# A change to a kernel

A Trainium2 kernel in Tile for eight cores. Each change is traced through the code before it is run; then its result is given, and at the end why.

## The inputs

From the reference program:

~~~python
D_MODEL = 1024
BATCH = 1
SEQ = 128
DEPTH = 2
DEC_BATCH = 1
DEC_SEQ = 128
PAST_LEN = 128
GRID_W = 64
N_HEADS = 4
QK_NOPE = 128
QK_ROPE = 64
V_DIM = 128
Q_LORA = 384
KV_LORA = 256
POOL_W = 512
POOL_GROUPS = 4
POOL_WINDOWS = (2, 4, 8, 16)
POOL_CH = POOL_W // POOL_GROUPS
D_MIX = N_HEADS * V_DIM + POOL_W
D_IN = Q_LORA + KV_LORA + QK_ROPE + POOL_W
D_FF = 2816
N_EXPERTS = 8
TOP_K = 2
D_FF_EXPERT = 3584
N_DENSE = (DEPTH + 1) // 2
N_MOE = DEPTH // 2
ROPE_BASE = 10000.0
EPS = 1e-6
Q_BLOCK = 128
kernel_name = "hymba_mla_pool_prefix_dit_step"
_drawn_inputs = setup_float32
def setup_float32(seed: int = 0) -> dict:
    key = jax.random.key(0)
    ks = iter(jax.random.split(key, 32))
    f32 = jnp.float32
    def nrm(shape, fan_in, mult=1.0):
        return jax.random.normal(next(ks), shape, f32) * (mult * fan_in ** -0.5)
    def gain(shape):
        return 1.0 + 0.02 * jax.random.normal(next(ks), shape, f32)
    return {
        "x_prompt": jax.random.normal(next(ks), (BATCH, SEQ, D_MODEL), f32),
        "x_sample": jax.random.normal(next(ks), (DEC_BATCH, DEC_SEQ, D_MODEL), f32),
        "c": jax.random.normal(next(ks), (DEC_BATCH, D_MODEL), f32),
        "cache_ckv": jax.random.normal(next(ks), (DEC_BATCH, DEPTH, PAST_LEN, KV_LORA), f32),
        "cache_kpe": jax.random.normal(next(ks), (DEC_BATCH, DEPTH, PAST_LEN, QK_ROPE), f32),
        "c_ctx": jax.random.normal(next(ks), (D_MODEL,), f32),
        "norm1_g": gain((DEPTH, D_MODEL)),
        "norm2_g": gain((DEPTH, D_MODEL)),
        "w_ada": nrm((DEPTH, D_MODEL, 6 * D_MODEL), D_MODEL, 0.5),
        "b_ada": 0.02 * jax.random.normal(next(ks), (DEPTH, 6 * D_MODEL), f32),
        "w_in": nrm((DEPTH, D_MODEL, D_IN), D_MODEL),
        "q_norm_g": gain((DEPTH, Q_LORA)),
        "kv_norm_g": gain((DEPTH, KV_LORA)),
        "w_uq": nrm((DEPTH, Q_LORA, N_HEADS * (QK_NOPE + QK_ROPE)), Q_LORA),
        "w_ukv": nrm((DEPTH, KV_LORA, N_HEADS * (QK_NOPE + V_DIM)), KV_LORA),
        "w_pool": nrm((DEPTH, POOL_GROUPS, POOL_CH, POOL_CH), POOL_CH),
        "pool_scale": gain((DEPTH, POOL_W)),
        "w_out": nrm((DEPTH, D_MIX, D_MODEL), D_MIX),
        "ffn_w_gate": nrm((N_DENSE, D_MODEL, D_FF), D_MODEL),
        "ffn_w_up": nrm((N_DENSE, D_MODEL, D_FF), D_MODEL),
        "ffn_w_down": nrm((N_DENSE, D_FF, D_MODEL), D_FF),
        "moe_w_router": nrm((N_MOE, D_MODEL, N_EXPERTS), D_MODEL),
        "moe_w_gate": nrm((N_MOE, N_EXPERTS, D_MODEL, D_FF_EXPERT), D_MODEL),
        "moe_w_up": nrm((N_MOE, N_EXPERTS, D_MODEL, D_FF_EXPERT), D_MODEL),
        "moe_w_down": nrm((N_MOE, N_EXPERTS, D_FF_EXPERT, D_MODEL), D_FF_EXPERT),
        "final_norm_g": gain((D_MODEL,)),
    }
def setup_float32(seed=0):
    import zlib
    import numpy as np
    out = dict(_drawn_inputs(seed))
    spreads = {}
    factors = {'cache_kpe': 3.466,
     'norm1_g': 2.874,
     'norm2_g': 3.145,
     'q_norm_g': 7.433,
     'kv_norm_g': 2.89,
     'pool_scale': 5.742,
     'final_norm_g': 2.796}
    for name, (base, spread) in spreads.items():
        noise = np.random.default_rng([zlib.crc32(name.encode()), seed]).standard_normal(out[name].shape)
        drawn = base * np.exp(spread * noise) if base else spread * noise
        out[name] = __import__('jax').numpy.asarray(drawn.astype(out[name].dtype))
    for name, factor in factors.items():
        out[name] = (out[name] * factor).astype(out[name].dtype)
    return out
def setup_inputs():
    return {k: jnp.asarray(v).astype(jnp.bfloat16) for k, v in setup_float32(0).items()}
~~~

## The kernel

This version passes the check below. Parts that the changes do not touch are left out, as marked.

~~~python
from contextlib import ExitStack
import ml_dtypes
import numpy as np
from concourse import mybir, bass
AF = mybir.ActivationFunctionType
ALU = mybir.AluOpType
AX = mybir.AxisListType
ET = mybir.EngineType
BF = mybir.dt.bfloat16
F32 = mybir.dt.float32
G = [list(range(8))]
EPS = 1e-6
# ... lines 13 to 22 stand in the diff
    ar = (tok // 64).astype(np.float32)[:, None] * fr
    ac = (tok % 64).astype(np.float32)[:, None] * fr
    ang = np.concatenate([ar, ar, ac, ac], axis=-1)
    cos, sin = np.cos(ang).T, np.sin(ang).T
    sgn = np.ones((64, 1), np.float32)
    sgn[0:16] = -1
    sgn[32:48] = -1
    i = np.arange(128)
    j = np.arange(8)
    for r in range(8):
        s, g = r // 4, r % 4
        if s == 0:
            t[r, 0:64, E_CS:E_CS + 128] = 1.0
        else:
            t[r, 0:64, E_CS:E_CS + 128] = cos
            t[r, 64:128, E_CS:E_CS + 128] = sin * sgn
        w = (2, 4, 8, 16)[g]
        lo, hi = np.maximum(i - w // 2, 0), np.minimum(i + w // 2, 128)
        cnt = (hi - lo).astype(np.float32)
        t[r, :, E_INV:E_INV + 128] = 1.0 / cnt
# ... lines 43 to 60 stand in the diff
                          axis=1).astype(ml_dtypes.bfloat16)
def input_shard_spec():
    h = ("core_b", "hbm")
    a = ("core_a", "core_b", "hbm")
    return {
# ... lines 66 to 68 left out
        "ffn_w_gate": (None, None, a), "ffn_w_up": (None, None, a),
        "ffn_w_down": (None, a, None),
        "moe_w_gate": (None, a, None, None), "moe_w_up": (None, a, None, None),
        "moe_w_down": (None, a, None, None), "moe_w_router": (None, a, None),
    }
def kernel(tc, ins, outs):
    nc = tc.nc
# ... lines 76 to 86 stand in the diff
    ctx = ExitStack()
    with ctx:
        P = ctx.enter_context(tc.sbuf_pool(name="p", bufs=1))
# ... lines 90 to 94 left out
        PS = p1.enter_context(tc.psum_pool(name="ps", bufs=2))
        ctx.enter_context(tc.manual_schedule(engines={ET.PE, ET.Activation, ET.DVE, ET.Pool, ET.SP}))
        def T(shape, dt, name):
            return P.tile(list(shape), dt, name=name)
# ... lines 99 to 101 left out
        def ps(dt=F32, w=512):
            return PSp[0].tile([128, w], dt, name="s")
        def slot():
            return RG.tile([128, 6144], BF, name="slot")
        def cut(t, off, a, b):
            return t[:, off:off + a * b].rearrange("p (a b) -> p a b", a=a)
        pidS = nc.sync.partition_id()
        pidV = V.partition_id()
        sV = (pidV >> 2).with_bounds(min_val=0, max_val=1)
        pid4 = pidS & 3
        vta = T([16, 128], BF, "vta")
        nc.sync.dma_start(out=vta[0:8, :], in_=ins["c_ctx"][:].rearrange("(k p) -> k p", p=128))
        nc.sync.dma_start(out=vta[8:16, :], in_=ins["c"][0].rearrange("(k p) -> k p", p=128))
        t16 = T([128, 384], BF, "t16")
        t16d = nc.inline_tensor(_table16())
        S.dma_start(out=t16[:], in_=t16d[:, :])
        vt1 = T([112, 128], BF, "vt1")
        slots = [slot() for _ in range(7)]
        small = slots[6]
        wadaA0 = cut(slots[0], 0, 8, 256)
        wadaB0 = cut(slots[0], 2048, 8, 512)
        wada1 = cut(slots[4], 0, 8, 768)
        adas = [ins["w_ada"][l].rearrange("(k p) c -> p k c", p=128) for l in range(2)]
        load(wadaA0, adas[0][:, :, bass.ds(pidS * 256, 256)])
# ... lines 126 to 136 stand in the diff
        GP.dma_start(out=vtb[18:20, :], in_=ins["pool_scale"][:, :])
        GP.dma_start(out=vtb[20:36, :], in_=ins["norm2_g"].rearrange("l (k p) -> (l k) p", p=128))
        GP.dma_start(out=vtb[0:8, :], in_=ins["final_norm_g"][:].rearrange("(k p) -> k p", p=128))
        W = [{} for _ in range(2)]
        def load_in(l):
            w = W[l]
            src = ins["w_in"][l].rearrange("(k p) c -> p k c", p=128)
# ... lines 144 to 152 stand in the diff
            w = W[l]
            w["uq"] = cut(small, 3072 + 576 * l, 3, 192)
            load(w["uq"], ins["w_uq"][l].rearrange("(k p) c -> p k c", p=128))
            w["ukv"] = cut(small, 4224 + 512 * l, 2, 256)
            load(w["ukv"], ins["w_ukv"][l].rearrange("(k p) c -> p k c", p=128))
            w["cckv"] = small[:, 5248 + 256 * l:5504 + 256 * l]
            load(w["cckv"], ins["cache_ckv"][0, l])
            w["ckpe"] = T([128, 2, 64], BF, f"ckpe{l}")
            load(w["ckpe"][:, 0, :], ins["cache_kpe"][0, l])
            w["pool"] = small[:, 5760 + 128 * l:5888 + 128 * l]
            load(w["pool"], ins["w_pool"][l, 0])
        def load_out(l):
            w = W[l]
            w["out"] = cut(small, 2048, 8, 128) if l else cut(slots[3], 5120, 8, 128)
            load(w["out"], ins["w_out"][l].rearrange("(k p) c -> p k c", p=128))
        wfg = cut(slots[2], 0, 8, 352)
        wfu = cut(slots[2], 2816, 8, 352)
# ... lines 170 to 210 stand in the diff
        K1024, K384, K256, KL2, KL16, K0 = [kc[:, i:i + 1] for i in range(6)]
        wsrc = T([128, 512], BF, "wsrc")
        V.memset(wsrc[:], 0.5)
        ones = T([128, 128], BF, "ones")
        V.memset(ones[:], 1.0)
# ... lines 216 to 224 left out
        for t_ in sgs + us:
            GP.memset(t_[:], 0.0)
        yT = T([128, 8, C], BF, "yT")
        GP.memset(yT[:], 0.0)
        iota = T([128, C], F32, "iota")
        GP.iota(iota[:], [[1, C]], base=0, channel_multiplier=0, allow_small_or_imprecise_dtypes=True)
        ident, ff, up = t16[:, 0:128], t16[:, 128:256], t16[:, 256:384]
        CS = tab[:, E_CS:E_CS + 128]
        def warm(n):
            for i in range(n):
                PE.matmul(WPS[:], lhsT=wsrc[:, 0:128], rhs=wsrc[:], start=True, stop=True)
        lnt = [0]
        def rpow(dst, src, bias, e, post=K0):
            n = dst.shape[0]
            tmp = WK.tile([128, 256], F32, name="lntmp")
            t_ = tmp[0:n, 0:dst.shape[1]]
            S.activation(t_, src, AF.Ln, bias=bias[0:n])
            S.activation(dst, t_, AF.Exp, bias=post[0:n], scale=e)
        def ag(dst, src, pat, kind="repeat"):
            with tc.collective(replica_groups=G, shared_outs=list(dst), sems=len(dst)) as cc:
                incs = []
                for d, s_, p_, sem in zip(dst, src, pat, cc.sems):
# ... lines 247 to 249 left out
                    incs.append(cc.remote_dma_broadcast_einops(d, s_, remote_sem=sem, **kw))
                for d, i_, sem in zip(dst, incs, cc.sems):
                    cc.wait_inc(sem, i_, acquire=[d])
# ... lines 253 to 256 left out
        S.preload_act_table_set("silu_and_others")
        warm(4)
        cond = T([128, 2, 8], BF, "cond")
        tp = ps(BF)
        PE.transpose(tp[:, 0:16], vta[:], ident[0:16, 0:16])
        S.activation(cond[:], tp[:, 0:16], AF.Silu)
        S.preload_act_table_set("natural_log_exp_and_others")
        warm(4)
        v1T = T([128, 112], F32, "v1T")
        tp = ps(BF)
        PE.transpose(tp[:, 0:112], vt1[:], ident[0:112, 0:112])
        V.tensor_copy(v1T[:], tp[:, 0:112])
        def ada_mm(w, nb, dst):
            p = ps()
            for b in range(nb):
# ... lines 272 to 274 left out
            V.tensor_copy(dst, p[:, 0:2 * nb])
        def add_bias(l, raw, b0, n):
            return V.tensor_tensor(mod[l][:, b0:b0 + n, :], raw.rearrange("p r (b c) -> p (r b) c", c=2),
                            v1T[:, 48 * l + b0:48 * l + b0 + n].unsqueeze(2).to_broadcast([128, n, 2]), ALU.add)
        stA = T([128, 4], F32, "stA")
        rvA = T([128, 8, 4], F32, "rvA")
        ada_mm(wadaA0, 2, stA[:])
# ... lines 282 to 288 stand in the diff
            for k in range(4 * h_, 4 * h_ + 4):
                for s in range(2):
                    PE.matmul((ACB if h_ else ACA)[:, (k % 4) * 128:(k % 4 + 1) * 128], lhsT=xin[:, s, k * 128:(k + 1) * 128], rhs=idA[:, s, :],
                              start=(s == 0), stop=(s == 1))
            hv = (ACB if h_ else ACA)[:].rearrange("p (a b) -> p a b", a=4)
            V.tensor_copy(xT[:, 4 * h_:4 * h_ + 4, :], hv)
            S.activation(sqx[:, 4 * h_:4 * h_ + 4, :], hv, AF.Square)
        xown = T([128, 2, 128], BF, "xown")
        V.tensor_copy(xown[:], xin[:, :, bass.ds(pidV * 128, 128)])
        nps = ps()
        for k in range(8):
            PE.matmul(nps[:, 0:128], lhsT=ones[:], rhs=sqx[:, k, :], start=(k == 0), stop=(k == 7))
        Rb0 = T([128, 128], BF, "Rb0")
        rpow(Rb0[:], nps[:, 0:128], K1024, -0.5)
        tp = ps(BF)
        for s in range(2):
            PE.transpose(tp[:, s * 128:(s + 1) * 128], xown[:, s, :], ident)
        xres = T([128, 2, 128], F32, "xA")
        V.tensor_copy(xres[:], tp[:, 0:256])
        xn = T([128, 8, 128], BF, "o1")
        V.tensor_tensor(xn[:], xT[:], Rb0[:].unsqueeze(1).to_broadcast([128, 8, 128]), ALU.mult)
        vbT = T([128, 36], F32, "vbT")
        tp = ps(BF)
        PE.transpose(tp[:, 0:36], vtb[:], ident[0:36, 0:36])
        V.tensor_copy(vbT[:], tp[:, 0:36])
        n1 = [v1T[:, 96 + 8 * l:104 + 8 * l] for l in range(2)]
        n2 = [vbT[:, 20 + 8 * l:28 + 8 * l] for l in range(2)]
        fg = vbT[:, 0:8]
        qg = [vbT[:, 8 + 3 * l:11 + 3 * l] for l in range(2)]
# ... lines 318 to 330 stand in the diff
        def perm(dst, src):
            d = dst.rearrange("p k (a b c) -> p k a b c", a=2, b=2)
            s_ = src.rearrange("p k (a b c) -> p k a b c", a=2, b=2)
# ... lines 334 to 336 left out
        def prep_small(l):
            w = W[l]
            uq = T([128, 3, 256], BF, f"uqs{l}")
            for k in range(3):
                V.tensor_scalar(uq[:, k, 0:192], w["uq"][:, k, :], qg[l][:, k:k + 1], None, ALU.mult)
            perm(uq[:, :, 192:256], uq[:, :, 128:192])
            w["uqs"] = uq
            ukv = T([128, 2, 256], BF, f"ukvs{l}")
            for k in range(2):
                V.tensor_scalar(ukv[:, k, 0:128], w["ukv"][:, k, 0:128], kg[l][:, k:k + 1], None, ALU.mult)
                V.tensor_scalar(ukv[:, k, 128:256], w["ukv"][:, k, 128:256], kg[l][:, k:k + 1], float(np.sqrt(192.0)), ALU.mult, ALU.mult)
            w["ukvs"] = ukv
            kT = T([128, 256], BF, f"kT{l}")
            kk = T([128, 256], BF, f"kk{l}")
            v = T([128, 2, 128], BF, f"v{l}")
            cT = T([128, 2, 128], BF, "m_ccT")
            V.tensor_copy(w["ckpe"][:, 1, :], w["ckpe"][:, 0, :])
            tp = ps(BF)
            for j in range(2):
                PE.transpose(tp[:, j * 128:(j + 1) * 128], w["cckv"][:, j * 128:(j + 1) * 128], ident)
            PE.transpose(tp[:, 256:384], w["ckpe"][:].rearrange("p a b -> p (a b)"), ident)
            V.tensor_copy(cT[:], tp[:, 0:256])
            V.tensor_copy(kk[:, 128:256], tp[:, 256:384])
            p = ps()
            for j in range(2):
                PE.matmul(p[:, 0:128], lhsT=w["ukv"][:, j, 0:128], rhs=cT[:, j, :], start=(j == 0), stop=(j == 1))
            for j in range(2):
                PE.matmul(p[:, 128:256], lhsT=cT[:, j, :], rhs=w["ukv"][:, j, 128:256], start=(j == 0), stop=(j == 1))
            V.tensor_copy(kT[:, 128:256], p[:, 0:128])
            V.tensor_copy(v[:, 1, :], p[:, 128:256])
            w["kT"], w["kk"], w["v"] = kT, kk, v
        def prep_kr(l):
            w = W[l]
            kr = T([128, 8, 128], BF, f"kr{l}")
# ... lines 371 to 379 stand in the diff
            V.scalar_tensor_tensor(t[:], mod[l][:, b0:b0 + 8, :], 1.0, g.unsqueeze(2).to_broadcast([128, 8, 2]), ALU.add, ALU.mult)
            return t
        gs1 = scale32(0, n1[0], 8, "gs1_0")
        gs1o = T([128, 8], F32, "gs1o")
        V.tensor_scalar(gs1o[:], gs1[:, :, bass.ds(sV, 1)].rearrange("p k a -> p (k a)"), 32.0, None, ALU.mult)
        sh1o = T([128, 8], F32, "sh1o")
        V.tensor_copy(sh1o[:], mod[0][:, 0:8, bass.ds(sV, 1)].rearrange("p k a -> p (k a)"))
        H0 = T([128, 8, 128], BF, "H")
        for k in range(8):
            if k % 3 == 2:
# ... lines 390 to 395 stand in the diff
            PR = {"kr": ACA[:, 0:128], 3: ACA[:, 128:256], 4: ACA[:, 256:384],
                  0: ACB[:, 0:128], 1: ACB[:, 128:256], 2: q2t[:, 0:128]}
            def proj(b):
                o = PR[b]
                for k in range(8):
                    lw = w["kr"][:, k, :] if b == "kr" else w["in"][:, k, b * 128:(b + 1) * 128]
                    PE.matmul(o, lhsT=lw, rhs=H[:, k, :], start=(k == 0), stop=(k == 7 and st is None))
                if st is not None:
                    c0 = 640 if b == "kr" else b * 128
                    PE.matmul(o, lhsT=st["brow"][0:1, c0:c0 + 128], rhs=st["rinv"], start=False, stop=True)
# ... lines 406 to 412 left out
            proj("kr")
            V.tensor_copy(cT[:, 3:5, :], kv)
            S.activation(sq[:, 3:5, :], kv, AF.Square)
            V.tensor_tensor(ks[:], PR["kr"], CS if st is None else st["CSR"], ALU.mult)
# ... lines 417 to 420 left out
            sp_ = ps()
            for k in range(2):
                PE.matmul(sp_[:, 0:128], lhsT=ones[:], rhs=sq[:, 3 + k, :], start=(k == 0), stop=(k == 1 and st is None))
# ... lines 424 to 436 left out
            V.tensor_tensor(w["kT"][:, 0:128], kp[:, 0:128], rkv[:], ALU.mult)
# ... lines 438 to 446 left out
            V.tensor_tensor(qr[:], qp[:, 128:256], CS, ALU.mult)
            for k in range(3):
                PE.matmul(sp_[:, 128:129], lhsT=sq[:, k, :], rhs=ones[:, 0:1], start=(k == 0), stop=(k == 2))
# ... lines 450 to 452 left out
            rpow(rs[:], sp_[:, 128:130], K384 if st is None else st["lnb"], -0.5, KL2)
            sc = pg()
# ... lines 455 to 460 stand in the diff
            pe_ = T([128, 256], BF, "m_pexp")
            S.activation(pe_[:], sc[:, 0:256], AF.Exp, bias=mx[:, 1:2], scale=rs[:, 0:1], accum_out=mx[:, 2:3])
            S.activation(w["v"][:, 0, :], kp[:, 128:256], AF.Copy, scale=rs[:, 1:2])
# ... lines 464 to 469 stand in the diff
            else:
                V.tensor_scalar(u[:], u_[:, 0:128], st["rtok"], None, ALU.mult)
            rz = T([128, 1], F32, "m_rz")
            V.reciprocal(rz[:], mx[:, 2:3])
            pn = T([128, 256], BF, "m_pn")
            V.tensor_scalar(pn[:], pe_[:], rz[:, 0:1], None, ALU.mult)
            PE.matmul(u_[:, 128:256], lhsT=u[:], rhs=band[:], start=True, stop=True)
            pt = ps(BF)
            for j in range(2):
                PE.transpose(pt[:, j * 128:(j + 1) * 128], pn[:, j * 128:(j + 1) * 128], ident)
# ... lines 480 to 485 left out
            V.tensor_tensor(pl[:], u_[:, 128:256], tab[:, E_INV:E_INV + 128], ALU.mult)
            mix = T([128, 2, 128], BF, "m_mix")
# ... lines 488 to 494 stand in the diff
            for k in range(2):
                V.scalar_tensor_tensor(cn[:, k, :], rkv[:], kg[l][:, k:k + 1], cT[:, 3 + k, :], ALU.mult, ALU.mult)
            tp = ps(BF)
            for k in range(2):
                PE.transpose(tp[:, k * 128:(k + 1) * 128], cn[:, k, :], ident)
            PE.transpose(tp[:, 256:320], w["kk"][0:64, 0:128], ident[0:64, 0:64])
            oc = T([128, 320], BF, f"oc{l}")
            V.tensor_copy(oc[:], tp[:, 0:320])
# ... lines 503 to 514 left out
        def own_pair(src, name):
            t = T([128, 2], F32, name)
            V.tensor_copy(t[:], src.rearrange("p a c -> p (a c)"))
            return t
        def prep_fold(name, g, gs_src, base, scale):
            gs = T([128, 2], F32, name + "gs")
            V.tensor_scalar(gs[:], gs_src, scale, None, ALU.mult)
            gg = T([128, 2], F32, name + "gg")
            V.tensor_tensor(gg[:], gs[:], g[:], ALU.mult)
            return gs, gg
        def fold_base(gs, base):
            xg_ = T([128, 2, 128], F32, "xgs")
            for s in range(2):
                GP.tensor_scalar(xg_[:, s, :], base[:, s, :], gs[:, s:s + 1], None, ALU.mult)
            return xg_
        def residual(dst, yp, base, g):
            for s in range(2):
                V.scalar_tensor_tensor(dst[:, s, :], yp[:, s * 128:(s + 1) * 128], g[:, s:s + 1], base[:, s, :], ALU.mult, ALU.add)
        def stat_row(x):
            sq = T([128, 256], BF, "srsq")
            S.activation(sq[:], x[:].rearrange("p a b -> p (a b)"), AF.Square)
            p = ps()
            PE.matmul(p[0:1, 0:256], lhsT=ones[:, 0:1], rhs=sq[:], start=True, stop=True)
# ... lines 538 to 543 left out
        def mid0():
            ada_mm(wadaB0, 4, stB[:])
# ... lines 546 to 556 stand in the diff
            gs2 = scale32(0, n2[0], 32, "gs2_0")
            cx["g2"] = own_pair(mod[0][:, bass.ds(pidV + 40, 1), :], "g2o0")
# ... lines 559 to 565 stand in the diff
        x1 = T([128, 2, 128], F32, "x1")
        residual(x1, yp, xres, cx["g1"])
        row = stat_row(x1)
# ... lines 569 to 575 stand in the diff
        PE.matmul(p[:, 0:256], lhsT=onesf[:], rhs=RA[:], start=True, stop=True)
        Rb = T([128, 256], F32, "Rb2")
# ... lines 578 to 580 left out
        V.tensor_tensor(rinv[:], rt[:], ind[:].rearrange("p a b -> p (a b)"), ALU.mult)
        rpow(Rb[:], p[:, 0:256], K1024, -0.5)
        S.preload_act_table_set("silu_and_others")
# ... lines 584 to 594 stand in the diff
            V.tensor_tensor(gm[0:fn], gp[0:fn, 0:256], Rb[0:fn], ALU.mult)
            S.activation(gm[0:fn], gm[0:fn], AF.Silu)
            V.tensor_tensor(um[0:fn], upp[0:fn, 0:256], Rb[0:fn], ALU.mult)
            V.tensor_tensor(hid[0:fn, fi, :], gm[0:fn], um[0:fn], ALU.mult)
# ... lines 599 to 601 left out
        for dp in range(4):
            t_ = pg()
            for d in range(2):
                for fi, (f0, fn) in enumerate(FB):
                    PE.matmul(t_[:, d * 256:(d + 1) * 256], lhsT=wfd[0:fn, fi, (2 * dp + d) * 128:(2 * dp + d + 1) * 128],
                              rhs=hid[0:fn, fi, :], start=(fi == 0), stop=(fi == 2))
            (V.tensor_copy if dp % 2 else S.copy)(fp[:, 2 * dp:2 * dp + 2, :], t_[:].rearrange("p (a b) -> p a b", a=2))
        S.preload_act_table_set("natural_log_exp_and_others")
# ... lines 610 to 613 left out
        g1ob = own_pair(mod[1][:, bass.ds(pidV + 16, 1), :], "g1o1")
        gs2b = scale32(1, n2[1], 32, "gs2_1")
        g2ob = own_pair(mod[1][:, bass.ds(pidV + 40, 1), :], "g2o1")
        sh2o = own_pair(mod[1][:, bass.ds(pidV + 24, 1), :], "sh2o")
        f1 = prep_fold("f1", cx["g2"], gs1b[:, bass.ds(pidV, 1), :].rearrange("p a c -> p (a c)"), x1, 32.0)
        f2 = prep_fold("f2", g1ob, gs2b[:, bass.ds(pidV, 1), :].rearrange("p a c -> p (a c)"), None, 32.0)
        fgo = T([128, 2], F32, "fgo")
        V.tensor_scalar(fgo[:], fg[:, bass.ds(pidV, 1)].to_broadcast([128, 2]), 32.0, None, ALU.mult)
        f3g = T([128, 2], F32, "f3g")
        V.tensor_tensor(f3g[:], fgo[:], g2ob[:], ALU.mult)
        xg1 = fold_base(f1[0], x1)
        prep_kr(1)
# ... lines 626 to 635 stand in the diff
                b = PE.matmul(p[:, 0:256], lhsT=ident, rhs=t[:, r, :], start=(r == 0), stop=(r == 7))
                if f is not None and r == 0:
# ... lines 638 to 643 left out
        V.tensor_copy(Yd[:].rearrange("p (s h) t -> p s h t", s=2), Y[:].unsqueeze(2).to_broadcast([128, 2, 4, 128]))
        x2 = T([128, 2, 128], F32, "xA")
        residual(x2, yp, x1, cx["g2"])
        row = stat_row(x2)
# ... lines 648 to 661 stand in the diff
        window(PE.matmul(p[:, 0:128], lhsT=onesf[:], rhs=RAo[:], start=True, stop=True), win5)
        PE.matmul(p[:, 128:129], lhsT=RAo[:], rhs=onesf[:, 0:1], start=True, stop=True)
# ... lines 664 to 668 left out
        V.tensor_scalar(eprow[:], p[0:1, 0:128], 1024 * EPS, 256 * EPS / 1024, ALU.add, ALU.mult)
        lnb = T([128, 1], F32, "lnb")
        V.tensor_scalar(lnb[:], p[:, 128:129], 1024 * EPS, 384 * EPS / 1024, ALU.add, ALU.mult)
        CSR = T([128, 128], F32, "CSR")
        V.tensor_tensor(CSR[:], R1[:, 0:128], CS, ALU.mult)
        st = dict(brow=brow, rinv=rinv1[:], CSR=CSR[:], rtok=R1[:, 128:129], eprow=eprow[:], lnb=lnb[:])
        wrf = T([128, 8], F32, "wrf")
        sh2r = T([128, 8, 128], BF, "sh2r")
        GP.memset(sh2r[:], 0.0)
# ... lines 678 to 684 stand in the diff
            V.tensor_tensor(sh2b[:, :, 0:1], mod[1][:, 24:32, 0:1], mod[1][:, 24:32, 1:2], ALU.subtract)
            V.tensor_copy(sh2b[:, :, 32:33], mod[1][:, 24:32, 1:2])
            cx["xg2"] = fold_base(f2[0], x2)
            tp = ps(BF, 1024)
# ... lines 689 to 695 stand in the diff
        lgp = ps()
        PE.matmul(lgp[0:8, 256:258], lhsT=wrf[:], rhs=sh2o[:], start=True, stop=True)
# ... lines 698 to 702 left out
        tp = ps()
        for s in range(2):
            PE.transpose(tp[:, s * 128:(s + 1) * 128], Yh[:, s, :], identf[:])
        row = stat_row(x1b)
        Yt = T([128, 2, 128], BF, "Y")
        V.tensor_copy(Yt[:], tp[:, 0:256].rearrange("p (a b) -> p a b", a=2))
        YTA = T([128, 8, 256], BF, "YA")
        RA = T([8, 256], F32, "RA")
# ... lines 711 to 717 stand in the diff
        for s in range(2):
            b = PE.matmul(p[:, s * 8:s * 8 + 8], lhsT=LA[:, s * 128:(s + 1) * 128], rhs=selb32[0:64], start=True, stop=True)
        for s in range(2):
            PE.matmul(p[:, 32 + s:33 + s], lhsT=RA[:, s * 128:(s + 1) * 128], rhs=onesf[:, 0:1], start=True, stop=True)
# ... lines 722 to 731 stand in the diff
                V.scalar_tensor_tensor(lg[:, i, s, :], p[:, s * 8:s * 8 + 8], rt6[:, s:s + 1], lb[:, i, s, :], ALU.mult, ALU.add)
        mo = T([128, 2, 2], F32, "mo")
        V.tensor_reduce(mo[:], lg[:], AX.X, ALU.max)
# ... lines 735 to 741 stand in the diff
        for j in range(2):
            PE.matmul(p[:, 2:3], lhsT=ones[:], rhs=selb[:, j:j + 1], start=(j == 0), stop=(j == 1))
        PE.matmul(p[:, 3:4], lhsT=ones[:], rhs=selb[:, 0:1], start=True, stop=True)
        PE.matmul(p[:, 0:1], lhsT=up, rhs=selb[:, 0:1], start=True, stop=True)
        PE.matmul(p[:, 1:2], lhsT=up, rhs=selb[:, 1:2], start=True, stop=False)
        PE.matmul(p[:, 1:2], lhsT=ones[:], rhs=selb[:, 0:1], start=False, stop=True)
# ... lines 748 to 751 left out
        V.tensor_scalar(off[:], selb[:], -1e4, 1e4, ALU.mult, ALU.add)
        V.tensor_copy(n0[:], p[0:1, 3:4])
        pos = T([128, 2], F32, "pos")
        V.tensor_tensor(pos[:], off[:], p[:, 0:2], ALU.add)
        Sr = T([128, 2, C], BF, "Sr")
        Sb = T([128, 2, C], BF, "Sb")
        for s in range(2):
            V.tensor_scalar(Sr[:, s, :], iota[:], pos[:, s:s + 1], rt6[:, s:s + 1], ALU.is_equal, ALU.mult)
        V.tensor_scalar(si[0:1, :], iota[0:1, :], n0[:, 0:1], None, ALU.is_lt)
# ... lines 761 to 770 stand in the diff
            r0, r1 = e.shape_register(4), e.shape_register(5)
            e.move_shape([r0, r1], [[(1, n_)], [(1, n_), (C, 4)]])
            regs[nm] = (r0, r1)
        p1.close()
        PY = ctx.enter_context(tc.psum_pool(name="py", bufs=1, reuse_waits="tile"))
# ... lines 776 to 780 left out
        for k in range(8):
            for s in range(2):
                PE.matmul(dyn(YAC[:, k, :], "pe"), lhsT=YTA[:, k, s * 128:(s + 1) * 128], rhs=dyn(Sr[:, s, :], "pe"), start=(s == 0), stop=False)
            PE.matmul(dyn(YAC[:, k, :], "pe"), lhsT=sh2r[:, k, :], rhs=dyn(si[:], "pe"), start=False, stop=True)
            if k == 3:
# ... lines 786 to 796 stand in the diff
            tp = ps(BF)
            for j in range(2):
                for s in range(2):
                    PE.transpose(tp[:, j * 256 + s * 128:j * 256 + (s + 1) * 128], Sb[:, s, j * 128:(j + 1) * 128], ident)
            V.tensor_copy(ST[:], tp[:, 0:512].rearrange("p (a b) -> p a b", a=2))
            p = ps()
            for j in range(2):
                for s in range(2):
                    PE.matmul(p[:, j:j + 1], lhsT=Sb[:, s, j * 128:(j + 1) * 128], rhs=gtb[:, s:s + 1], start=(s == 0), stop=(s == 1))
            V.tensor_copy(gsl[:], p[:, 0:2])
        hs = {}
        def down(fi):
            hh, wd = hs.pop(fi)
            for d in range(8):
                PE.matmul(dyn(YAC[:, d, :], "pe"), lhsT=wd[:, d * 128:(d + 1) * 128], rhs=dyn(hh[:], "pe"),
                          start=(fi == 0 and d % 2 == 0), stop=(fi == 2 * NCH - 1), skip_group_check=True)
        for ci in range(NCH):
            wg, wu, wd = chunks[ci]
            for b in range(2):
                fi = 2 * ci + b
                t_ = pg()
                for h_, w_ in ((0, wg), (1, wu)):
                    for k in range(8):
                        PE.matmul(dyn(t_[:, h_ * C:(h_ + 1) * C], "pe"), lhsT=w_[:, k, b * 128:(b + 1) * 128],
                                  rhs=dyn(xg[:, k, :], "pe"), start=(k == 0), stop=(k == 7))
                sg, uu = sgs[fi % 2], us[fi % 2]
                S.activation(dyn(sg[:], "act"), dyn(t_[:, 0:C], "act"), AF.Silu)
# ... lines 824 to 850 left out
        for dp in range(4):
            t_ = pg()
# ... lines 853 to 862 left out
        tp = pg(BF)
# ... lines 864 to 885 left out
        S.dma_start(out=outs[0][0], in_=o[:].rearrange("p a b -> p (a b)"))
# ... lines 887 to 889 left out
~~~

## The check

Each version is built for the chip and then run in the instruction-level simulator with its race detector on. The run must end, and the outputs must be finite and agree with the reference within bounds. A version can fail by a data race, a semaphore race, a deadlock, NaN or inf, wrong values, a read of memory that it has not written, or a refusal by the build. The simulator fills memory that was never written with NaN and refuses most reads of bytes that still belong to an earlier tile. Tile gives a tile its slot at its first write; tiles of one tag take their slots in the order in which the code first writes them, while other ready work may be reordered; a deadlock over slots is found when the kernel is built.

## Change 1, to the kernel above

~~~diff
--- before.py
+++ after.py
@@ -13,10 +13,13 @@
 C = 256
 NCH = 14
 NSLOT = 8
-(E_CS, E_INV, E_BAND, E_SEL, E_OH, E_NEG, E_OWN, E_TB, E_SC, E_END) = (
-    0, 128, 256, 384, 392, 400, 408, 416, 424, 432)
+HEAD = 0.95e6
+TRICKLE = 0.55e6
+(E_CS, E_INV, E_BAND, E_END) = (0, 128, 256, 384)
+(E_SEL, E_OH, E_NEG, E_OWN, E_TB, E_SC, F_END) = (0, 8, 16, 24, 32, 40, 48)
 def _table():
     t = np.zeros((8, 128, E_END), np.float32)
+    f = np.zeros((8, 128, F_END), np.float32)
     half = 32
     tok = np.arange(128)
     fr = 10000.0 ** (-np.arange(0, half, 2, dtype=np.float32) / half)
@@ -43,18 +46,18 @@
         b = ((i[:, None] >= lo) & (i[:, None] < hi)).astype(np.float32)
         b[i, i] -= cnt
         t[r, :, E_BAND:E_BAND + 128] = b
-        t[r, :, E_SEL:E_SEL + 8] = (i[:, None] % 8 == j[None, :])
-        t[r, :, E_OH + r] = 1.0
-        t[r, :, E_NEG + r] = -1e30
-        t[r, :, E_OWN:E_OWN + 8] = -1e30
-        t[r, :, E_OWN + r] = 0.0
-        t[r, :, E_TB:E_TB + 8] = np.where(j < r, 0.0, np.float32(1.2e-38))
-        t[r, :, E_SC + 0] = float(s == 0)
-        t[r, :, E_SC + 1] = float(s == 1)
-        t[r, 0, E_SC + 2] = 1.0
-        t[r, 1, E_SC + 3] = 1.0
-        t[r, 0, E_SC + 4] = -1e30 if s == 0 else 0.0
-    return t
+        f[r, :, E_SEL:E_SEL + 8] = (i[:, None] % 8 == j[None, :])
+        f[r, :, E_OH + r] = 1.0
+        f[r, :, E_NEG + r] = -1e30
+        f[r, :, E_OWN:E_OWN + 8] = -1e30
+        f[r, :, E_OWN + r] = 0.0
+        f[r, :, E_TB:E_TB + 8] = np.where(j < r, 0.0, np.float32(1.2e-38))
+        f[r, :, E_SC + 0] = float(s == 0)
+        f[r, :, E_SC + 1] = float(s == 1)
+        f[r, 0, E_SC + 2] = 1.0
+        f[r, 1, E_SC + 3] = 1.0
+        f[r, 0, E_SC + 4] = -1e30 if s == 0 else 0.0
+    return t, f
 def _table16():
     i = np.arange(128)
     return np.concatenate([np.eye(128), i[:, None] % 64 == i[None, :] % 64, i[:, None] < i[None, :]],
@@ -76,11 +79,23 @@
     V, S, GP, PE = nc.vector, nc.scalar, nc.gpsimd, nc.tensor
     SYNC = mybir.DependencyInfo(mybir.DependencyClass.Sync, mybir.DependencyReason.DATA)
     FB = [(0, 128), (128, 128), (256, 96)]
-    def load(out, in_):
+    def load(out, in_, limit=None):
         b = nc.sync.dma_start(out=out, in_=in_)
         if gate[0] is not None:
             tc.add_manual_dep(b.ins, gate[0], SYNC, reason="load window")
+        n = 2
+        for d in out.shape:
+            n *= d
+        if limit is not None:
+            tot = n
+            for name, nb in reversed(recent):
+                tot += nb
+                if tot > limit:
+                    tc.add_manual_dep(b.ins, name, SYNC, reason="bounded queue")
+                    break
+        recent.append((b.ins.name, n))
     gate = [None]
+    recent = []
     def window(b, f):
         gate[0] = b.ins.name
         f()
@@ -126,11 +141,14 @@
         S.dma_start(out=vt1[0:96, :], in_=ins["b_ada"].rearrange("l (k p) -> (l k) p", p=128))
         S.dma_start(out=vt1[96:112, :], in_=ins["norm1_g"].rearrange("l (k p) -> (l k) p", p=128))
         tab = T([128, E_END], F32, "tab")
-        tabd = nc.inline_tensor(_table())
-        nc.sync.dma_start(out=tab[:], in_=tabd[bass.ds(pidS, 1), :, :].rearrange("a p f -> p (a f)"))
+        fl = T([128, F_END], F32, "fl")
+        big_table, small_table = _table()
+        tabd = nc.inline_tensor(big_table)
+        fld = nc.inline_tensor(small_table)
+        nc.sync.dma_start(out=fl[:], in_=fld[bass.ds(pidS, 1), :, :].rearrange("a p f -> p (a f)"))
         xin = cut(slots[3], 3072, 2, 1024)
-        load(xin[:, 0, :], ins["x_prompt"][0])
-        load(xin[:, 1, :], ins["x_sample"][0])
+        load(xin[:, 0, :], ins["x_prompt"][0], HEAD)
+        load(xin[:, 1, :], ins["x_sample"][0], HEAD)
         vtb = T([36, 128], BF, "vtb")
         GP.dma_start(out=vtb[8:14, :], in_=ins["q_norm_g"].rearrange("l (k p) -> (l k) p", p=128))
         GP.dma_start(out=vtb[14:18, :], in_=ins["kv_norm_g"].rearrange("l (k p) -> (l k) p", p=128))
@@ -144,9 +162,13 @@
             st_ = slots[5 if l else 1]
             w["in"] = cut(st_, 0, 8, 640)
             w["kpe"] = cut(st_, 5120, 8, 64)
-            load(w["kpe"], src[:, :, 640:704])
-            load(w["in"][:, 0:4, :], src[:, 0:4, 0:640])
-            load(w["in"][:, 4:8, :], src[:, 4:8, 0:640])
+            lim = None if l else HEAD
+            load(w["kpe"], src[:, :, 640:704], lim)
+            for h_ in range(4):
+                load(w["in"][:, 2 * h_:2 * h_ + 2, :], src[:, 2 * h_:2 * h_ + 2, 0:640], lim)
+        def load_u(l):
+            w = W[l]
+            src = ins["w_in"][l].rearrange("(k p) c -> p k c", p=128)
             w["u"] = cut(small, 1024 * l, 8, 128)
             load(w["u"], src[:, :, bass.ds(pid4 * 128 + 704, 128)])
         def load_small(l):
@@ -170,41 +192,65 @@
         wfd = cut(slots[3], 0, 3, 1024)
         wr = T([128, 8], BF, "wr")
         load_in(0)
-        load_small(0)
+        def moe_pieces():
+            for ci in range(NCH):
+                t = slot()
+                wg, wu, wd = cut(t, 0, 8, 256), cut(t, 2048, 8, 256), cut(t, 4096, 2, 1024)
+                chunks.append((wg, wu, wd))
+                f0 = ci * 256
+                for d_, nm in ((wg, "moe_w_gate"), (wu, "moe_w_up")):
+                    src = ins[nm][0, 0].rearrange("(k p) f -> p k f", p=128)
+                    for h_ in range(2):
+                        yield d_[:, 4 * h_:4 * h_ + 4, :], src[:, 4 * h_:4 * h_ + 4, f0:f0 + 256]
+                src = ins["moe_w_down"][0, 0, f0:f0 + 256].rearrange("(k p) c -> p k c", p=128)
+                for h_ in range(2):
+                    yield wd[:, h_:h_ + 1, :], src[:, h_:h_ + 1, :]
+        chunks = []
+        pieces = moe_pieces()
+        def moe_load(n, limit=None):
+            for _ in range(n):
+                nxt = next(pieces, None)
+                if nxt is None:
+                    return
+                load(nxt[0], nxt[1], limit)
         def win1():
+            load_small(0)
+            load_u(0)
+            nc.sync.dma_start(out=tab[:], in_=tabd[bass.ds(pidS, 1), :, :].rearrange("a p f -> p (a f)"))
             for h_ in range(2):
                 load(wadaB0[:, 4 * h_:4 * h_ + 4], adas[0][:, 4 * h_:4 * h_ + 4, bass.ds(pidS * 512 + 2048, 512)])
             load_out(0)
-            load(wfg, ins["ffn_w_gate"][0].rearrange("(k p) c -> p k c", p=128))
-            load(wfu, ins["ffn_w_up"][0].rearrange("(k p) c -> p k c", p=128))
+            fgs = ins["ffn_w_gate"][0].rearrange("(k p) c -> p k c", p=128)
+            fus = ins["ffn_w_up"][0].rearrange("(k p) c -> p k c", p=128)
+            for h_ in range(2):
+                load(wfg[:, 4 * h_:4 * h_ + 4], fgs[:, 4 * h_:4 * h_ + 4])
+            for h_ in range(4):
+                load(wfu[:, 2 * h_:2 * h_ + 2], fus[:, 2 * h_:2 * h_ + 2], TRICKLE)
         def win2():
-            load(wfd[:, 0:2, :], ins["ffn_w_down"][0, 0:256].rearrange("(k p) c -> p k c", p=128))
-            load(wfd[0:96, 2, :], ins["ffn_w_down"][0, 256:352])
+            for i_ in range(2):
+                load(wfd[:, i_, :], ins["ffn_w_down"][0, i_ * 128:(i_ + 1) * 128])
+            load(wfd[0:96, 2, :], ins["ffn_w_down"][0, 256:352], TRICKLE)
+            moe_load(2, TRICKLE)
         def win3():
             for h_ in range(4):
                 load(wada1[:, 2 * h_:2 * h_ + 2], adas[1][:, 2 * h_:2 * h_ + 2, bass.ds(pidS * 768, 768)])
+            load_small(1)
             load_in(1)
+            load_u(1)
+            moe_load(2, TRICKLE)
         def win4():
-            load_small(1)
-        def win5():
             load_out(1)
             load(wr[:], ins["moe_w_router"][0])
-            chunks.append(load_chunk(0))
-            chunks.append(load_chunk(1))
+            moe_load(1)
+            moe_load(2, TRICKLE)
+        def win5():
+            moe_load(9)
+            moe_load(3, TRICKLE)
         def win6():
-            pass
+            moe_load(2)
+            moe_load(3, TRICKLE)
         def win7():
-            for ci in range(2, NCH):
-                chunks.append(load_chunk(ci))
-        chunks = []
-        def load_chunk(ci):
-            t = slot()
-            wg, wu, wd = cut(t, 0, 8, 256), cut(t, 2048, 8, 256), cut(t, 4096, 2, 1024)
-            f0 = ci * 256
-            load(wg, ins["moe_w_gate"][0, 0].rearrange("(k p) f -> p k f", p=128)[:, :, f0:f0 + 256])
-            load(wu, ins["moe_w_up"][0, 0].rearrange("(k p) f -> p k f", p=128)[:, :, f0:f0 + 256])
-            load(wd, ins["moe_w_down"][0, 0, f0:f0 + 256].rearrange("(k p) c -> p k c", p=128))
-            return wg, wu, wd
+            moe_load(100)
         kc = T([128, 8], F32, "kc")
         for i, v_ in enumerate([1024 * EPS, 384 * EPS, 256 * EPS, 0.5 * float(np.log(2.0)), float(np.log(16.0)), 0.0]):
             V.memset(kc[:, i:i + 1], v_)
@@ -282,7 +328,7 @@
         ag([rvA[:]], [stA[:]], [AGP])
         idA = T([128, 2, 128], BF, "idA")
         for s in range(2):
-            V.tensor_scalar(idA[:, s, :], ident, tab[:, E_SC + s:E_SC + s + 1], None, ALU.mult)
+            V.tensor_scalar(idA[:, s, :], ident, fl[:, E_SC + s:E_SC + s + 1], None, ALU.mult)
         xT = T([128, 8, 128], BF, "o0")
         sqx = T([128, 8, 128], BF, "xsc")
         for h_ in range(2):
@@ -318,13 +364,12 @@
         kg = [vbT[:, 14 + 2 * l:16 + 2 * l] for l in range(2)]
         psc = [vbT[:, 18 + l:19 + l] for l in range(2)]
         band = T([128, 128], BF, "band")
-        V.tensor_copy(band[:], tab[:, E_BAND:E_BAND + 128])
         mrow = T([1, 256], BF, "mrow")
         V.memset(mrow[:], 0.0)
-        V.tensor_scalar(mrow[0:1, 128:256], ones[0:1, :], tab[0:1, E_SC + 4:E_SC + 5], None, ALU.mult)
+        V.tensor_scalar(mrow[0:1, 128:256], ones[0:1, :], fl[0:1, E_SC + 4:E_SC + 5], None, ALU.mult)
         ind = T([2, 2, 128], F32, "ind")
         for s in range(2):
-            V.tensor_copy(ind[:, s, :], tab[0:2, E_SC + 2 + s:E_SC + 3 + s].to_broadcast([2, 128]))
+            V.tensor_copy(ind[:, s, :], fl[0:2, E_SC + 2 + s:E_SC + 3 + s].to_broadcast([2, 128]))
         si = T([128, C], BF, "si")
         GP.memset(si[:], 0.0)
         GP.memset(si[32:33, :], 1.0)
@@ -371,9 +416,8 @@
             V.tensor_copy(kr[:, :, 0:64], w["kpe"])
             perm(kr[:, :, 64:128], w["kpe"])
             w["kr"] = kr
-        prep_small(0)
         prep_kr(0)
-        warm(4)
+        warm(5)
         window(add_bias(0, rvA[:], 0, 16), win1)
         def scale32(l, g, b0, name):
             t = T([128, 8, 2], F32, name)
@@ -390,6 +434,7 @@
                 S.activation(H0[:, k, :], xn[:, k, :], AF.Identity, bias=sh1o[:, k:k + 1], scale=gs1o[:, k:k + 1])
             else:
                 V.tensor_scalar(H0[:, k, :], xn[:, k, :], gs1o[:, k:k + 1], sh1o[:, k:k + 1], ALU.mult, ALU.add)
+        prep_small(0)
         def mixer(l, H, st, mid, wait_work):
             w = W[l]
             q2t = pg()
@@ -455,6 +500,8 @@
             PE.matmul(sc[:, 0:256], lhsT=ones[0:1, :], rhs=mrow[:], start=True, stop=False)
             PE.matmul(sc[:, 0:256], lhsT=qn[:], rhs=w["kT"][:], start=False, stop=False)
             PE.matmul(sc[:, 0:256], lhsT=qr[:], rhs=w["kk"][:], start=False, stop=True)
+            if l == 0:
+                GP.tensor_copy(band[:], tab[:, E_BAND:E_BAND + 128])
             mx = T([128, 3], F32, "m_mx")
             V.tensor_reduce(mx[:, 0:1], sc[:, 0:256], AX.X, ALU.max)
             V.tensor_scalar(mx[:, 1:2], mx[:, 0:1], rs[:, 0:1], -1.0, ALU.mult, ALU.mult)
@@ -464,6 +511,7 @@
             u_ = ps()
             for k in range(8):
                 PE.matmul(u_[:, 0:128], lhsT=H[:, k, :], rhs=w["u"][:, k, :], start=(k == 0), stop=(k == 7))
+            mid()
             u = T([128, 128], BF, "m_u")
             if st is None:
                 V.tensor_copy(u[:], u_[:, 0:128])
@@ -488,7 +536,6 @@
             S.copy(mix[:, 0, :], op[:, 0:128])
             PE.matmul(op[:, 128:256], lhsT=w["pool"], rhs=pl[:], start=True, stop=True)
             V.tensor_scalar(mix[:, 1, :], op[:, 128:256], psc[l], None, ALU.mult)
-            mid()
             mixa = T([128, 8, 256], BF, "m_mixa")
             ag([mixa[:]], [mix[:].rearrange("p a b -> p (a b)")], [AGP])
             cn = T([128, 2, 128], BF, "m_cn")
@@ -546,11 +593,26 @@
             ag([rvB[:]], [stB[:]], [AGP])
         sh2c = T([128, 8, 2], BF, "sh2c")
         fb = T([2, 2, 352], BF, "fb")
-        def ffn_bias(i_, wf):
+        def bias_rows(dst, blocks, sh, n):
             p = ps()
-            for k in range(8):
-                PE.matmul(p[0:2, 0:352], lhsT=sh2c[:, k, :], rhs=wf[:, k, :], start=(k == 0), stop=(k == 7))
-            V.tensor_copy(fb[:, i_, :], p[0:2, 0:352])
+            for i_, (lw, c0, cn) in enumerate(blocks):
+                for k in range(8):
+                    PE.matmul(p[0:cn, n * i_:n * i_ + n], lhsT=lw(k), rhs=sh(k), start=(k == 0), stop=(k == 7))
+            t = T([128, 32], BF, "brt")
+            V.memset(t[:], 0.0)
+            nb = len(blocks)
+            V.tensor_copy(t[:, 0:n * nb], p[:, 0:n * nb])
+            tp = ps(BF, 1024)
+            for i_, (lw, c0, cn) in enumerate(blocks):
+                PE.transpose(tp[0:n, c0:c0 + cn], t[0:cn, n * i_:n * i_ + n], ident[0:cn, 0:cn])
+            tot = blocks[-1][1] + blocks[-1][2]
+            V.tensor_copy(dst, tp[0:n, 0:tot])
+        def ffn_bias():
+            blocks = []
+            for j, wf in enumerate((wfg, wfu)):
+                for f0, fn in FB:
+                    blocks.append((lambda k, wf=wf, f0=f0, fn=fn: wf[:, k, f0:f0 + fn], 352 * j + f0, fn))
+            bias_rows(fb[:].rearrange("p a b -> p (a b)"), blocks, lambda k: sh2c[:, k, :], 2)
         def wait0():
             add_bias(0, rvB[:], 16, 32)
             cx["g1"] = own_pair(mod[0][:, bass.ds(pidV + 16, 1), :], "g1o0")
@@ -559,7 +621,7 @@
             cx["f"] = prep_fold("f0", cx["g1"], gs2[:, bass.ds(pidV, 1), :].rearrange("p a c -> p (a c)"), xres, 32.0)
             cx["xg"] = fold_base(cx["f"][0], xres)
             V.tensor_copy(sh2c[:], mod[0][:, 24:32, :])
-            ffn_bias(0, wfg)
+            warm(2)
         yp = mixer(0, H0, None, mid0, wait0)
         Y = T([128, 2, 128], BF, "Y")
         residual(Y, yp, cx["xg"], cx["f"][1])
@@ -569,7 +631,7 @@
         YA = T([128, 8, 256], BF, "YA")
         RA = T([8, 256], F32, "RA")
         ag([YA[:], RA[:]], [Y[:].rearrange("p a b -> p (a b)"), row[:]], [AGP, ROWS])
-        ffn_bias(1, wfu)
+        ffn_bias()
         st1 = T([128, 12], F32, "st1")
         rv1 = T([128, 8, 12], F32, "rv1")
         p = ps()
@@ -584,11 +646,13 @@
         hid = T([128, 3, 256], BF, "hid")
         for fi, (f0, fn) in enumerate(FB):
             gp, upp = pg(), pg()
-            for (t_, wf, bi) in ((gp, wfg, 0), (upp, wfu, 1)):
+            both = ((gp, wfg, 0), (upp, wfu, 1))
+            for (t_, wf, bi) in both:
                 for k in range(8):
                     b = PE.matmul(t_[0:fn, 0:256], lhsT=wf[:, k, f0:f0 + fn], rhs=YA[:, k, :], start=(k == 0), stop=False)
                     if fi == 0 and bi == 0 and k == 0:
                         window(b, win3)
+            for (t_, wf, bi) in both:
                 PE.matmul(t_[0:fn, 0:256], lhsT=fb[:, bi, f0:f0 + fn], rhs=rinv[:], start=False, stop=True)
             gm = WK.tile([128, 256], F32, name="gm")
             um = WK.tile([128, 256], F32, name="um")
@@ -626,10 +690,10 @@
         sh1b = T([128, 8], BF, "sh1b")
         V.tensor_copy(sh1b[:], mod[1][:, 0:8, bass.ds(sV, 1)].rearrange("p k a -> p (k a)"))
         brow = T([1, 768], BF, "brow")
-        p = ps()
-        for k in range(8):
-            PE.matmul(p[0:1, 0:512], lhsT=sh1b[:, k:k + 1], rhs=W[1]["in"][:, k, 0:512], start=(k == 0), stop=(k == 7))
-        V.tensor_copy(brow[:, 0:512], p[0:1, 0:512])
+        blocks = [(lambda k, c=c: W[1]["in"][:, k, c * 128:(c + 1) * 128], c * 128, 128) for c in range(5)]
+        blocks.append((lambda k: W[1]["kr"][:, k, :], 640, 128))
+        bias_rows(brow[:], blocks, lambda k: sh1b[:, k:k + 1], 1)
+        prep_small(1)
         def sum8(t, f=None):
             p = pg()
             for r in range(8):
@@ -648,14 +712,7 @@
         H1 = T([128, 8, 128], BF, "H")
         RA = T([8, 256], F32, "RA")
         ag([H1[:], RA[:]], [Yd[:], row[:]], [A2A, ROWS])
-        p = ps()
-        for k in range(8):
-            PE.matmul(p[0:1, 0:128], lhsT=sh1b[:, k:k + 1], rhs=W[1]["in"][:, k, 512:640], start=(k == 0), stop=(k == 7))
-        for k in range(8):
-            PE.matmul(p[0:1, 128:256], lhsT=sh1b[:, k:k + 1], rhs=W[1]["kr"][:, k, :], start=(k == 0), stop=(k == 7))
-        V.tensor_copy(brow[:, 512:768], p[0:1, 0:256])
-        prep_small(1)
-        warm(2)
+        warm(3)
         RAo = T([8, 128], F32, "RAo")
         V.tensor_copy(RAo[:], RA[:, bass.ds(sV * 128, 128)])
         p = ps()
@@ -678,7 +735,7 @@
         sh2b = T([128, 8, 64], BF, "sh2b")
         GP.memset(sh2b[:], 0.0)
         identf = T([128, 128], F32, "identf")
-        selb32 = tab[:, E_SEL:E_SEL + 8]
+        selb32 = fl[:, E_SEL:E_SEL + 8]
         def wait1():
             V.tensor_copy(wrf[:], wr[:])
             V.tensor_copy(identf[:], ident)
@@ -689,7 +746,7 @@
             for k in range(8):
                 PE.transpose(tp[0:64, k * 128:(k + 1) * 128], sh2b[:, k, :], ident)
             V.tensor_copy(sh2r[0:64], tp[0:64, 0:1024].rearrange("p (a b) -> p a b", a=8))
-            warm(6)
+            warm(2)
         yp = mixer(1, H1, st, lambda: None, wait1)
         Yh = T([128, 2, 128], F32, "Yh")
         residual(Yh, yp, cx["xg2"], f2[1])
@@ -711,7 +768,7 @@
         LA = T([64, 258], F32, "LA")
         ag([LA[:], RA[:], YTA[:]], [lgs[:], row[:], Yt[:].rearrange("p a b -> p (a b)")], [ROWS, ROWS, AGP])
         xg3 = fold_base(fgo, x1b)
-        warm(8)
+        warm(4)
         p = ps()
         for s in range(2):
             PE.matmul(p[:, 16 + s * 8:24 + s * 8], lhsT=LA[:, 256 + s:257 + s].to_broadcast([64, 128]), rhs=selb32[0:64], start=True, stop=True)
@@ -722,10 +779,11 @@
         window(b, win7)
         rt6 = T([128, 2], F32, "rt6")
         rpow(rt6[:], p[:, 32:34], K1024, -0.5)
+        S.preload_act_table_set("silu_and_others")
         lb = T([128, 2, 2, 8], F32, "lb")
         lbp = p[:, 16:32].rearrange("p (s e) -> p s e", s=2)
         for i, o_ in enumerate((E_NEG, E_OWN)):
-            V.tensor_tensor(lb[:, i], lbp, tab[:, o_:o_ + 8].unsqueeze(1).to_broadcast([128, 2, 8]), ALU.add)
+            V.tensor_tensor(lb[:, i], lbp, fl[:, o_:o_ + 8].unsqueeze(1).to_broadcast([128, 2, 8]), ALU.add)
         lg = T([128, 2, 2, 8], F32, "lg")
         for i in range(2):
             for s in range(2):
@@ -735,7 +793,7 @@
         cntb = T([128, 2], F32, "cntb")
         junk = T([128, 8], F32, "junk")
         for s in range(2):
-            V.scalar_tensor_tensor(junk[:], lg[:, 0, s, :], mo[:, 1, s:s + 1], tab[:, E_TB:E_TB + 8], ALU.subtract, ALU.is_ge, accum_out=cntb[:, s:s + 1])
+            V.scalar_tensor_tensor(junk[:], lg[:, 0, s, :], mo[:, 1, s:s + 1], fl[:, E_TB:E_TB + 8], ALU.subtract, ALU.is_ge, accum_out=cntb[:, s:s + 1])
         selb = T([128, 2], BF, "selb")
         V.tensor_scalar(selb[:], cntb[:], 1.5, None, ALU.is_lt)
         p = ps()
@@ -761,10 +819,8 @@
         for s in range(2):
             V.tensor_scalar(Sb[:, s, :], iota[:], pos[:, s:s + 1], None, ALU.is_equal)
         dv = T([128, 4], F32, "dv")
-        V.tensor_tensor(dv[:, 0:2], mo[:, 0, :], mo[:, 1, :], ALU.subtract)
-        V.tensor_scalar(dv[:, 0:2], dv[:, 0:2], 80.0, None, ALU.min)
-        S.activation(dv[:, 2:4], dv[:, 0:2], AF.Exp)
-        S.preload_act_table_set("silu_and_others")
+        GP.tensor_tensor(dv[:, 0:2], mo[:, 1, :], mo[:, 0, :], ALU.subtract)
+        S.activation(dv[:, 2:4], dv[:, 0:2], AF.Tanh, scale=0.5)
         regs = {}
         for nm, e in (("pe", PE), ("act", S), ("dve", V)):
             n_ = e.value_load(cnt[0:1, 0:1], min_val=1, max_val=C)
@@ -786,11 +842,8 @@
                 S.activation(dyn(xg[:, 0:4, :], "act", 1), dyn(YAC[:, 0:4, :], "act", 1), AF.Copy)
             if k == 7:
                 V.tensor_copy(dyn(xg[:, 4:8, :], "dve", 1), dyn(YAC[:, 4:8, :], "dve", 1))
-        gte = T([128, 2], F32, "gte")
-        V.tensor_scalar(gte[:], dv[:, 2:4], 1.0, None, ALU.add)
-        V.reciprocal(gte[:], gte[:])
         gtb = T([128, 2], BF, "gtb")
-        V.tensor_copy(gtb[:], gte[:])
+        GP.tensor_scalar(gtb[:], dv[:, 2:4], 0.5, 0.5, ALU.mult, ALU.add)
         ST = T([128, 2, 256], BF, "ST")
         gsl = T([128, 2], F32, "gsl")
         def slot_maps():
~~~

### Trace

1. Hunks in order.
- Constants: the 48 flag columns leave `_table()` for a second table `fl`; `E_END` becomes 384.
- `load` gains `limit` and the `recent` list with Sync deps.
- `fl` is loaded early; `tab` is loaded inside `win1`.
- `load_in` is cut in four, and `load_u` is split off.
- Windows 1 to 7 are reshuffled; the MoE loads become a generator of six pieces per chunk.
- `idA`, `mrow`, `ind`, `selb32`, `lb` and `junk` read `fl`.
- `band` is now copied on GpSimd inside the mixer.
- `prep_small(0)` moves behind H0, and `prep_small(1)` moves before the H1 collective.
- `mid()` moves up, between `u_` and `u`.
- `bias_rows` is new (psum tag `s` twice, SBUF `brt`) and serves `fb` and `brow`.
- In the FFN the bias matmuls follow both projections.
- The gate changes from Exp and reciprocal to Tanh, with GpSimd around it.

2. Do the `fl` columns match? `E_SEL` is 0, `E_OH` 8, `E_NEG` 16, `E_OWN` 24, `E_TB` 32 and `E_SC` 40, ending at 48. The highest index written is `E_SC + 4` = 44. Every printed flag read now names `fl`: `idA`, `mrow`, `ind`, `selb32`, `lb`, `junk`. CS, INV and BAND stay at 0, 128 and 256 in `tab`. `fl` is written by the SP DMA before `xin` is issued, ahead of `idA`.

3. `tab` is written in `win1`, called at `window(add_bias(...), win1)`. Its printed readers (`CS` in the mixer and for `CSR`, `band`, `pl`) are traced later, so Tile sees a read after a write. `band` is copied on GpSimd from SBUF to SBUF, and its reader `PE.matmul(u_[:, 128:256], ..., rhs=band[:])` comes after. The operands are legal for GpSimd.

4. Can the `limit` deps form a cycle? `load` appends its own name after it scans `recent`, so each dep points to an earlier DMA on the same in-order SP stream. A MoE gate piece is 128·4·256·2 = 262144 bytes, so with 0.55e6 the third most recent piece of that size is waited on (524288 is below the limit, 786432 above). The waits are on older DMAs only, so this adds no cycle.

5. MoE pieces per window: win2 takes 2, win3 2, win4 3, win5 12, win6 5, which makes 24, or four whole chunks. `win7` asks for 100 and gets the remaining 60 of 14·6 = 84.
- Chunk 0 takes the eighth RG slot, which no earlier tile uses.
- Chunk 1 (piece 7, win4) reuses the slot of an earlier tile; the last reader of `slots[0]` is `ada_mm(wadaB0...)` in mixer 0.
- Chunk 2 reuses `slots[1]` (w_in of layer 0) and chunk 3 `slots[2]` (`wfg`, `wfu`); these begin in win5, which is gated on a matmul after the FFN.
- Chunk 4 and later, in win7, follow mixer 1.

Where a chunk reuses the place of one of the seven `slots`, that tile's readers precede the gate in the printed order. The call sites of win2, win4 and win6 are left out.

6. Weights of layer 1: `load_small(1)`, `load_in(1)` and `load_u(1)` are in win3, gated on the first FFN matmul. `prep_kr(1)` and `prep_small(1)` come after it. `small` regions: u at 0 and 1024, out(1) at 2048 to 3072, uq from 3072. They are disjoint.

7. The moved `mid()`: does the `ps` tag of two slots still suffice? `u_` is live until `pl` reads `u_[:, 128:256]`. `ada_mm` takes `p = ps()` and releases it after `V.tensor_copy(dst, ...)`; `pt = ps(BF)` then needs a slot. `u_` keeps one, and the slot of `p` is freed by a DVE copy that depends only on matmuls ahead of `pt`. With slots taken from a free pool this runs: `pt` gets the slot of `p`. The allocation rule over a still-live `u_` would matter only under strict rotation, which the free pool of Tile does not impose.

8. `bias_rows` for `ffn_bias`, by hand. `blocks` holds six entries: (f0, fn) = (0,128), (128,128), (256,96) for `wfg`, then the same for `wfu` at offset 352. n = 2.
- i_=0: `p[0:128, 0:2]`, all 128 partitions.
- i_=1: `p[0:128, 2:4]`.
- i_=2: cn = 96, `PE.matmul(p[0:cn, n * i_:n * i_ + n], ...)` writes `p[0:96, 4:6]`.
- i_=3 and i_=4: `p[0:128, 6:8]` and `p[0:128, 8:10]`.
- i_=5: `p[0:96, 10:12]`.

The groups run one after another on disjoint columns, so clearing the bits by `start` hurts no finished sum.

9. Then `V.tensor_copy(t[:, 0:n * nb], p[:, 0:n * nb])` reads `p[0:128, 0:12]`. Are partitions 96 to 127 of columns 4:6 and 10:12 written by anyone in this tile? No line of `bias_rows` writes them: there is no memset of `p`, and `V.memset(t[:], 0.0)` clears only the SBUF destination, which the copy overwrites. Could the quadrant effect of a matmul count as a write? The Trainium skill's PSUM page says that a matmul touches the 32-partition quadrants it writes and leaves data of inactive partitions untouched; 96 columns are exactly three quadrants, so the fourth gets neither data nor bits.

10. What lies in those bytes? `ps` has two slots under one tag and has been used many times with 128-partition tiles (`nps`, `tp` of `xown`, `ada_mm`), so the bytes belong to an earlier tile of the slot. The simulator refuses such a read; had they never been written they would hold NaN. The transposes read only `t[0:cn, ...]`, so the stale values would not reach `fb`, but the read itself is the fault. The previous code read only `p[0:2, 0:352]`, which was fully written.

11. Second use, `brow`: six blocks of 128 partitions with n = 1 fill `p[0:128, 0:6]`, and the copy reads exactly that. `tp` is 1024 bf16 = 2 KiB, one bank; 768 columns are used. This call is sound.

12. FFN reorder: both projections keep `start` on k=0 and `stop` on the bias matmul, in separate `pg` tiles. Sound.

13. Gate: formerly 1/(1+exp(mo0−mo1)), now 0.5·tanh((mo1−mo0)/2)+0.5, the same function and without overflow. The operands are SBUF and legal for GpSimd. Whether Tanh is in the silu set is not stated by the Trainium skill; the printed lines cannot settle it, and at most an extra table load would follow.

14. Weighing: the only fault met is the copy of `p[:, 0:12]` in `ffn_bias`, on every schedule, after mixer 0 and ahead of the FFN. The forecast is a refused read of PSUM bytes that this tile never wrote.

Verdict before the run: it reads memory that it has not written, or goes out of bounds (chance of passing: 14 in 100).

### Result

The version read memory that it had not written, or went out of bounds.

~~~text
concourse.bass_interp.WorkerFailure: Worker process crashed during simulation: 1 (exit code 1), 2 (exit code 1), 3 (exit code 1), 4 (exit code 1), 5 (exit code 1), 6 (exit code 1), 7 (exit code 1), 8 (exit code 1)
Worker 1 raised RuntimeError: Attempt to read data for psum tensor s_608 (id: 24) accessed memory that's potentially conflicting with
- s_550 (line 118, id: 21)
(The other workers' errors are in this exception's `raised`, and on stderr.)
~~~

## Trying a fix

Steps 9 and 10 found it: s_608 is the `p` of `bias_rows` called by `ffn_bias`, and s_550 (line 118, id 21) the earlier tile of tag `s` whose bytes remain. Each block must be copied over its own `cn` partitions only.

~~~diff
--- before.py
+++ after.py
@@ -601,6 +601,6 @@
             t = T([128, 32], BF, "brt")
             V.memset(t[:], 0.0)
-            nb = len(blocks)
-            V.tensor_copy(t[:, 0:n * nb], p[:, 0:n * nb])
+            for i_, (lw, c0, cn) in enumerate(blocks):
+                V.tensor_copy(t[0:cn, n * i_:n * i_ + n], p[0:cn, n * i_:n * i_ + n])
             tp = ps(BF, 1024)
             for i_, (lw, c0, cn) in enumerate(blocks):
~~~

Each copy now reads exactly what its block's matmuls wrote, 96 or 128 partitions by `n` columns, and each transpose reads exactly what was copied. The count of `ps` tiles and all sizes stay the same; only five more small Vector copies per call appear. What remains is a second fault that the crash hid: a race in the reshuffled windows or bounded loads, or wrong values from the Tanh gate. That risk is moderate. Chance of passing: 77 in 100.

The patched version passed the check.

The run confirms that the copy of `p` was the fault and that the feared second fault did not show; the patched version was not run on a chip. It cures: each copy reads only written bytes, and nothing of the change is given up. Only the two blocks with `cn` = 96 needed the narrower read; `brow` was already sound.

## Why change 1 failed

The deciding rule is the stated check's: most reads, a Vector copy's among them, may not touch bytes that still belong to an earlier tile, even where no later line uses the values. Before the change, `ffn_bias` evacuated two fully written rows, so its copy stayed inside what its matmuls had produced.

Only the checker objects. On a chip the copy would carry leftover values into `t[96:128]`, but the transposes of those blocks read `t[0:cn, ...]`, so `fb` would be unchanged (not run).

The trace in hindsight. The forecast was right, and by the real cause; steps 8 to 10 decided it.

Step 4 miscounts with "the third most recent piece of that size is waited on": `tot` starts at the new load's own 262144, reaches 524288 with the last entry and 786432 with the one before, so the dep goes to the second most recent earlier piece, the third only if the new piece itself is counted. The argument against a cycle stands.

Step 5 pairs chunks with slots by the order of the `slot()` calls, but a tile gets its slot at its first write. `slots[3]` is first written (by `xin`) before `slots[1]` and `slots[2]`, and with `win2` called before `win3`, as numbered, chunk 0 is first written before `slots[4]` and `slots[5]`. Chunk 0 is then the sixth tile of its tag, not the eighth, and the printed lines do not show that chunks 2 and 3 reuse `slots[1]` and `slots[2]`; the size of the pool rests on left-out `RG` lines.

Step 13's "at most an extra table load" is too low a bound: were Tanh outside the preloaded set, one load would serve it and another would bring the set back for `AF.Silu`, and neither would change a value. The patched version passed with the moved `mid()` and the Tanh gate as the change left them.

To carry over. When several matmul results of different partition counts are gathered into one PSUM tile, compare the rectangle that the evacuating copy reads with the partitions and columns that each matmul, or a memset of that same tile, wrote, even if later lines ignore the extra corner.
